# A change to a kernel

A Trainium2 kernel in raw Bass. Each change is traced through the code before it is run; then its result is given, and at the end why.

## The inputs

From the reference program:

~~~python
D_MODEL = 1024
BATCH = 1
SEQ = 2048
DEPTH = 1
DEC_BATCH = 8
DEC_SEQ = 8
PAST_LEN = 4096
PAGE_SIZE = 128
MIX_WIDTH = D_MODEL
ATT_HEADS = 8
ATT_KV_HEADS = 2
ATT_HEAD_DIM = 64
ATT_GROUP = ATT_HEADS // ATT_KV_HEADS
WINDOW = 128
ATT_BLOCK = WINDOW
ATT_SCALE = ATT_HEAD_DIM ** -0.5
ML_HEADS = 4
ML_V_DIM = 128
ML_QK_DIM = 64
ML_CHUNK = 64
ML_SCALE = ML_QK_DIM ** -0.5
D_FF = 2816
CONV_W = 3
EPS = 1e-6
ATT_Q_W = ATT_HEADS * ATT_HEAD_DIM
ATT_KV_W = ATT_KV_HEADS * ATT_HEAD_DIM
ML_QK_W = ML_HEADS * ML_QK_DIM
ML_V_W = ML_HEADS * ML_V_DIM
IN_WIDTH = ATT_Q_W + 2 * ATT_KV_W + 2 * ML_QK_W + 2 * ML_V_W + 2 * ML_HEADS
kernel_name = "hymba_swa_sink_mlstm_convffn_step"
_drawn_inputs = setup_inputs
def setup_inputs(seed: int = 0) -> dict:
    key = jax.random.key(seed)
    ks = jax.random.split(key, 24)
    f32 = jnp.float32
    nrm = lambda k, shape, s: jax.random.normal(k, shape, f32) * s
    b_gates = jnp.concatenate([
        nrm(ks[11], (DEPTH, ML_HEADS), 0.1),
        3.0 + nrm(ks[12], (DEPTH, ML_HEADS), 0.5)], axis=-1)
    return {
        "x_prompt": nrm(ks[0], (BATCH, SEQ, D_MODEL), 1.0),
        "x_sample": nrm(ks[1], (DEC_BATCH, DEC_SEQ, D_MODEL), 1.0),
        "cache_attn_k": nrm(ks[2], (DEPTH, DEC_BATCH, WINDOW, ATT_KV_HEADS, ATT_HEAD_DIM), 1.0),
        "cache_attn_v": nrm(ks[3], (DEPTH, DEC_BATCH, WINDOW, ATT_KV_HEADS, ATT_HEAD_DIM), 1.0),
        "state_mlstm_C": nrm(ks[4], (DEPTH, DEC_BATCH, ML_HEADS, ML_V_DIM, ML_QK_DIM), 0.1),
        "state_mlstm_n": nrm(ks[5], (DEPTH, DEC_BATCH, ML_HEADS, ML_QK_DIM), 0.1),
        "state_mlstm_m": nrm(ks[6], (DEPTH, DEC_BATCH, ML_HEADS), 1.0),
        "cache_ffn_conv": nrm(ks[7], (DEPTH, DEC_BATCH, CONV_W - 1, D_FF), 1.0),
        "norm_mix_w": 1.0 + nrm(ks[8], (DEPTH, D_MODEL), 0.02),
        "w_in": nrm(ks[9], (DEPTH, D_MODEL, IN_WIDTH), D_MODEL ** -0.5),
        "b_gates": b_gates,
        "q_norm_w": 1.0 + nrm(ks[13], (DEPTH, ATT_HEAD_DIM), 0.02),
        "k_norm_w": 1.0 + nrm(ks[14], (DEPTH, ATT_HEAD_DIM), 0.02),
        "sinks": nrm(ks[15], (DEPTH, ATT_HEADS), 0.5),
        "ml_norm_w": 1.0 + nrm(ks[16], (DEPTH, ML_V_W), 0.02),
        "w_out": nrm(ks[17], (DEPTH, MIX_WIDTH, D_MODEL), MIX_WIDTH ** -0.5),
        "norm_ffn_w": 1.0 + nrm(ks[18], (DEPTH, D_MODEL), 0.02),
        "w_ffn_in": nrm(ks[19], (DEPTH, D_MODEL, 2 * D_FF), D_MODEL ** -0.5),
        "conv_w": nrm(ks[20], (DEPTH, CONV_W, D_FF), CONV_W ** -0.5),
        "conv_b": nrm(ks[21], (DEPTH, D_FF), 0.02),
        "w_down": nrm(ks[22], (DEPTH, D_FF, D_MODEL), D_FF ** -0.5),
    }
def setup_inputs(seed=0):
    import zlib
    import numpy as np
    out = dict(_drawn_inputs(seed))
    spreads = {}
    factors = {'q_norm_w': 8.0,
     'k_norm_w': 2.9,
     'sinks': 64.0,
     'ml_norm_w': 6.984,
     'norm_ffn_w': 2.904,
     'conv_b': 5.636}
    for name, (base, spread) in spreads.items():
        noise = np.random.default_rng([zlib.crc32(name.encode()), seed]).standard_normal(out[name].shape)
        drawn = base * np.exp(spread * noise) if base else spread * noise
        out[name] = __import__('jax').numpy.asarray(drawn.astype(out[name].dtype))
    for name, factor in factors.items():
        out[name] = (out[name] * factor).astype(out[name].dtype)
    return out
~~~

## The kernel

This version passes the check below. Parts that the changes do not touch are left out, as marked.

~~~python
from contextlib import ExitStack
import concourse.bass as bass
from concourse import mybir
F32 = mybir.dt.float32
F32R = mybir.dt.float32r
ALU = mybir.AluOpType
ACT = mybir.ActivationFunctionType
AX = mybir.AxisListType.X
P = 128
D = 1024
KC = D // P
SEQ = 2048
NT = SEQ // P
SB, ST = 8, 8
NS = SB * ST
HQ, HKV, HD = 8, 2, 64
GQ = HQ // HKV
WIN = 128
MH, MQK, MV = 4, 64, 128
MVE = MV + 1
FF = 2816
# ... lines 22 to 24 left out
ATT_SCALE = HD ** -0.5
# ... lines 26 to 29 left out
KVW = HKV * HD
# ... lines 31 to 51 left out
def wait(eng, sem, value):
    if isinstance(value, int) and value <= 0:
        return
    eng.wait_ge(sem, value)
# ... lines 56 to 58 left out
    def mark(self, ins):
        ins.then_inc(self.sem, 1)
    def wait(self, eng, tile, step=None):
        step = self.per - 1 if step is None else step
        wait(eng, self.sem, self.per * tile.n + step + 1)
# ... lines 64 to 66 left out
    def mark(self, dma, tile):
        dma.then_inc(self.sems[tile.p], 16)
    def wait(self, eng, tile):
        wait(eng, self.sems[tile.p], 16 * self.per * (tile.h + 1))
# ... lines 71 to 94 left out
def tiles_loop(eng, step, first, last, peel=14):
# ... lines 96 to 102 left out
class Weight:
# ... lines 104 to 112 left out
    def load(self, sp, columns):
        self.loads = 2 * 16 * len(columns)
        for c in range(KC):
            at = 0
            for src in columns:
                n = src.shape[-1]
                sp.dma_start(self.raw[:, c, at:at + n], src[c * P:(c + 1) * P, :]).then_inc(self.landed[c // 2], 16)
# ... lines 120 to 129 left out
    def round(self, nc, act, chunks=range(KC)):
        for c in chunks:
            act.wait_ge(self.landed[c // 2], self.loads)
            nc.scalar.activation(self.hi[:, c, :], self.raw[:, c, :], ACT.Copy).then_inc(self.rounded, 1)
    def subtract(self, nc, dve, chunks=range(KC)):
        for c in chunks:
            dve.wait_ge(self.rounded, c + 1)
            nc.vector.tensor_tensor(self.lo[:, c, :], self.raw[:, c, :], self.hi[:, c, :].bitcast(F32),
                                    ALU.subtract).then_inc(self.split, 1)
class MlstmStart:
# ... lines 140 to 143 left out
        self.z_ready = ahead.steps("ml_z_ready", ML_G)
# ... lines 145 to 153 left out
    def project(self, nc, pe, bank, g):
# ... lines 155 to 157 left out
        if g >= 2:
            self.z_ready.wait(pe, t, g - 2)
# ... lines 160 to 170 left out
def store_os(sp, o_dram, start):
    for kv in range(HKV):
        for bq in range(2):
            for b4 in range(4):
                tok = SEQ + (bq * 4 + b4) * ST
                sp.dma_start(o_dram[tok:tok + ST, kv * GQ * HD:(kv + 1) * GQ * HD].rearrange("t (j d) -> j t d", j=GQ),
                             start.os[b4 * 32:(b4 + 1) * 32, 2 * kv + bq, :]).then_inc(start.os_out, 16)
# ... lines 178 to 187 left out
class OutStart:
# ... lines 189 to 214 left out
    def load_x(self, sp, p, ins):
        src = ins["x_sample"].rearrange("b t d -> (b t) d") if p.sample else ins["x_prompt"][0, p.row:p.row + P, :]
        self.x_in.mark(sp.dma_start(self.x1[0:p.rows, p.p, :], src), p)
# ... lines 218 to 220 left out
    def round_w(self, nc, act, chunks):
        for c in chunks:
            act.wait_ge(self.w_landed[c // 2], 32)
            nc.scalar.activation(self.w_hi[:, c, :], self.w_raw[:, c, :], ACT.Copy).then_inc(self.w_rounded, 1)
    def split_w(self, nc, dve, chunks):
        for c in chunks:
            dve.wait_ge(self.w_rounded, c + 1)
            nc.vector.tensor_tensor(self.w_lo[:, c, :], self.w_raw[:, c, :], self.w_hi[:, c, :].bitcast(F32), ALU.subtract).then_inc(self.w_ready, 1)
    def turn_o(self, nc, pe, banks, ident):
        p = Position(0)
        self.o_in.wait(pe, p)
        for b in range(2):
            for c in range(4):
                ins_ = nc.tensor.transpose(banks[b][:, c * P:(c + 1) * P], self.o[:, 0, (b * 4 + c) * P:(b * 4 + c + 1) * P], ident[:, :])
            self.o_turned.mark(ins_)
    def round_o(self, nc, act, banks):
        p = Position(0)
        for b in range(2):
            self.o_turned.wait(act, p, b)
            self.o_rounded.mark(nc.scalar.activation(self.o_hi[0][:, b * 512:(b + 1) * 512], banks[b][:, :], ACT.Copy))
    def split_o(self, nc, dve, banks):
        p = Position(0)
        for b in range(2):
            self.o_rounded.wait(dve, p, b)
            at = slice(b * 512, (b + 1) * 512)
            self.o_split.mark(nc.vector.tensor_tensor(self.o_lo[0][:, at], banks[b][:, :], self.o_hi[0][:, at].bitcast(F32), ALU.subtract))
# ... lines 247 to 255 left out
class Constants:
    def __init__(self, nc, C, ins, k):
        self.nc, self.C, self.ins = nc, C, ins
# ... lines 259 to 262 left out
    def load(self, sp):
        nc, C, ins, landed = self.nc, self.C, self.ins, self.landed
        for dst, src in (
# ... lines 266 to 269 left out
        ):
            sp.dma_start(dst[:, :], src).then_inc(landed, 16)
        with nc.allow_non_contiguous_dma(reason="a few gate biases and sinks"):
            for g, dst in enumerate((C["bias_i"], C["bias_f"])):
                sp.dma_start(dst[0:MH, :], ins["b_gates"][0, g * MH:(g + 1) * MH].rearrange("(h a) -> h a", a=1)).then_inc(landed, 16)
            sp.dma_start(C["sink_rows"][0:GQ, :], ins["sinks"][0, :].rearrange("(k j) -> j k", j=GQ)).then_inc(landed, 16)
# ... lines 276 to 279 left out
    def select(self, pool, out, pattern, base, mult, fill, op=ALU.not_equal, in_=None):
# ... lines 281 to 283 left out
    def build_first(self, pool):
        nc, C = self.nc, self.C
        self.done(nc.gpsimd.memset(C["ident"][:], 0.0))
        self.done(nc.gpsimd.memset(C["mhalf"][:], -0.5))
        self.select(pool, C["ident"][:, :], [[-1, P]], 0, 1, 1.0)
    FIRST = 3
    ALL = 26
    def build_rest(self, pool):
        nc, C = self.nc, self.C
        for buf in (C["mask"], C["cap"], C["sel_head"], C["sel_t"], C["sel_j"], C["mask_s8"], C["blk"], C["cap64"]):
# ... lines 294 to 304 left out
        self.select(pool, C["sel_t"][:, :].rearrange("k (b t) -> k b t", t=ST), [[0, P // ST], [-1, ST]], 0, 1, 1.0)
        self.select(pool, C["sel_j"][:, :].rearrange("k (a j t) -> k a j t", j=GQ, t=ST), [[0, P // 32], [-1, GQ], [0, ST]], 0, 1, 1.0)
        self.select(pool, C["mask_s8"][:, :], [[1, WIN + ST]], 0, -1, NEG, op=ALU.is_gt)
        self.select(pool, C["mask_s8"][:, :], [[-1, WIN + ST]], WIN, 1, NEG, op=ALU.is_ge)
# ... lines 309 to 312 left out
def attention(nc, C, bank, ins, outs, h_dram, o_dram, w, start, load_ahead):
    with ExitStack() as ctx:
        k = Stage(nc, ctx, "att")
        const = Constants(nc, C, ins, k)
        next_w = start.w
        w.use(k, "w")
        k.sb("w_rest", [P, KC * (next_w.width - 2 * w.width)])
# ... lines 320 to 332 left out
        qss = k.sb("qss", [P, HQ + HKV])
        qvar = k.sb("qvar", [P, HQ + HKV])
        qr = k.sb("qr", [P, HQ + HKV])
# ... lines 336 to 352 left out
        ck = k.sb("ck", [P, SB, KVW])
        cv = k.sb("cv", [P, SB, KVW])
        ckT = k.sb("ckT", [P, SB, WIN + ST])
        vnew = k.sb("vnew", [ST, SB, KVW])
        qTs = k.sb("qTs", [P, SB, GQ * ST])
        mask_s = k.sb("mask_s", [P, WIN + ST])
        sink_s = k.sb("sink_s", [P, HKV])
        ss = k.sb("ss", [P, 4, WIN + ST])
        stat = k.sb("stat", [P, 8, 4])
# ... lines 362 to 375 left out
        z_ready = k.steps("z_ready", 2)
# ... lines 377 to 383 left out
        qk_turned = k.steps("qk_turned", 2)
        q_kept = k.steps("q_kept")
        k_kept = k.steps("k_kept")
# ... lines 387 to 392 left out
        p_kept_a = k.steps("p_kept_a", 2)
        p_kept_v = k.steps("p_kept_v", 2)
# ... lines 395 to 400 left out
        samp = Tile(0, NT)
        s_in, sT_done, s_mask, s_keep, s_score, s_dve, s_act, s_turn, s_pv, s_os = (
            k.sem(n) for n in ("s_in", "s_turned", "s_mask", "s_keep", "s_score", "s_dve", "s_act", "s_turn", "s_pv", "s_os"))
# ... lines 404 to 412 left out
        def _(sp):
# ... lines 414 to 419 left out
            def store_h(t):
                h_split.wait(sp, t)
                cols = slice(0, D)
                if t.c == NT:
                    for part, src in ((0, h_hi), (1, h_lo)):
                        h_out.mark(sp.dma_start(h_dram[NT, :, part, :].rearrange("p (c r) -> p c r", c=KC)[:, :, 0:NS],
                                                src[:, t.p, :].bitcast(F32).rearrange("p (c r) -> p c r", c=KC)[:, :, 0:NS]), t)
# ... lines 427 to 437 left out
            def load_caches():
                sp.dma_start(ck[:, :, :], ins["cache_attn_k"][0].rearrange("b s k d -> s b (k d)")).then_inc(s_in, 16)
                sp.dma_start(cv[:, :, :], ins["cache_attn_v"][0].rearrange("b s k d -> s b (k d)")).then_inc(s_in, 16)
                for b_ in range(SB):
                    for cache, out in ((ins["cache_attn_k"], outs["k_sample"]), (ins["cache_attn_v"], outs["v_sample"])):
                        sp.dma_start(out[0, b_, 0:WIN - ST].rearrange("s k d -> s (k d)"),
                                     cache[0, b_, ST:WIN].rearrange("s k d -> s (k d)")).then_inc(s_out, 16)
            def period(t):
                static = isinstance(t.i, int)
                load_x(t + 2) if not (static and t.c + 2 > NT) else None
                if static and t.c == 0:
                    store_h(t)
                store_h(t + 1)
                if static and t.c == 0:
                    load_caches()
                if static and t.c == 1:
                    load_ahead(sp)
                if not (static and t.c < 2):
# ... lines 456 to 462 left out
            z_ready.wait(sp, samp)
            for b_ in range(SB):
                sp.dma_start(vnew[:, b_, :], z[b_ * ST:(b_ + 1) * ST, samp.p, QW + KVW:ATT_W]).then_inc(s_vnew, 16)
# ... lines 466 to 470 left out
            for b_ in range(SB):
                sp.dma_start(outs["v_sample"][0, b_, WIN - ST:WIN].rearrange("s k d -> s (k d)"),
                             z[b_ * ST:(b_ + 1) * ST, samp.p, QW + KVW:ATT_W]).then_inc(s_out, 16)
            qk_normed.wait(sp, samp)
            for b_ in range(SB):
                sp.dma_start(outs["k_sample"][0, b_, WIN - ST:WIN].rearrange("s k d -> s (k d)"),
                             kn_s[b_ * ST:(b_ + 1) * ST, :]).then_inc(s_out, 16)
# ... lines 478 to 485 left out
        def _(pe):
            def turn_h(t):
                r = rows(t)
                x_normed.wait(pe, t)
                for b in range(2):
                    if b == 0:
                        q_kept.wait(pe, t - 2)
                    elif not (isinstance(t.i, int) and t.c < 2):
                        z_ready.wait(pe, t - 1, 0)
                    h_split.wait(pe, t - 1, b)
                    for c in range(4):
                        ins_ = nc.tensor.transpose(h_bank(t, b)[:, c * P:c * P + r],
                                                   hn[0:r, (b * 4 + c) * P:(b * 4 + c + 1) * P], C["ident"][0:r, 0:r])
                    h_turned.mark(ins_)
            def project(t, g, chunks=range(KC)):
# ... lines 501 to 504 left out
                z_ready.wait(pe, t - 1, g)
# ... lines 506 to 513 left out
            def turn_p(t, first=False, banks=range(4)):
                for b in banks:
                    s_exp.wait(pe, t, b // 2)
                    for hh in range(2):
                        h = 2 * b + hh
                        for part in ((1,) if first else (0, 1)):
                            at = hh * 256 + part * P
                            ins_ = nc.tensor.transpose(bank[4 + b][:, at:at + P],
                                                       s[:, h * 256 + part * P:h * 256 + (part + 1) * P], C["ident"][:, :])
                    p_turned.mark(ins_)
            def turn_qk(t):
# ... lines 525 to 527 left out
                for j in range(GQ):
                    ins_ = nc.tensor.transpose(bank[2][:, j * P:j * P + r], qn[0:r, j * P:(j + 1) * P], C["ident"][0:r, 0:r])
                qk_turned.mark(ins_)
                o_ready.wait(pe, t - 2)
                qk_turned.mark(nc.tensor.transpose(bank[3][:, 0:r], kn[0:r, :], C["ident"][0:r, 0:r]))
            def values(t, first=False):
                p_kept_a.wait(pe, t)
                p_kept_v.wait(pe, t)
                v_kept.wait(pe, t)
                k_kept.wait(pe, t + 1)
                for h in range(HQ):
                    kv = h // GQ
                    if not first:
                        nc.tensor.matmul(bank[3][:, h * HD:(h + 1) * HD], pT[:, h * 256:h * 256 + P],
                                         v[:, 1 - t.p, kv * HD:(kv + 1) * HD], start=True, stop=False)
                    ins_ = nc.tensor.matmul(bank[3][:, h * HD:(h + 1) * HD], pT[:, h * 256 + P:(h + 1) * 256],
                                            v[:, t.p, kv * HD:(kv + 1) * HD], start=first, stop=True)
                pv.mark(ins_)
            def scores(t, first=False):
                q_kept.wait(pe, t)
                k_kept.wait(pe, t)
                for b in range(4):
                    if b < 2:
                        p_kept_a.wait(pe, t - 1, b)
                    else:
                        p_kept_v.wait(pe, t - 1, b - 2)
                    for hh in range(2):
                        h = 2 * b + hh
                        half, j = h // GQ, h % GQ
                        part = slice(half * HD, (half + 1) * HD)
                        for pr in ((1,) if first else (0, 1)):
                            keys = kT[part, t.p if pr else 1 - t.p, :]
# ... lines 560 to 565 stand in the diff
            turn_h(Tile(0, 1))
            project(Tile(0, 0), 0, range(4, KC))
            project(Tile(0, 0), 1)
            pe.wait_ge(const.built, const.ALL)
            def period(t):
                static = isinstance(t.i, int)
                project(t + 1, 0)
                turn_qk(t)
                if not (static and t.c == 0):
                    turn_p(t - 1, first=static and t.c == 1, banks=range(2))
                project(t + 1, 1, range(4))
                if not (static and t.c == 0):
                    turn_p(t - 1, first=static and t.c == 1, banks=range(2, 4))
# ... lines 579 to 617 stand in the diff
            for g in range(4):
                nc.tensor.transpose(bank[6][:, g * P:(g + 1) * P], ss[:, g, 0:WIN], C["ident"][:, :])
                ins_ = nc.tensor.transpose(bank[7][0:ST, g * P:(g + 1) * P], ss[:, g, WIN:WIN + ST], C["ident"][:, :])
            ins_.then_inc(s_turn, 1)
            start.project(nc, pe, bank, 1)
            pe.wait_ge(s_dve, 9)
            pe.wait_ge(s_vnew, 16 * SB)
            o_ready.wait(pe, last)
            for g in range(4):
                kv, bq = g // 2, g % 2
                for b4 in range(4):
                    b_ = bq * 4 + b4
                    out = bank[3][b4 * 32:(b4 + 1) * 32, g * HD:(g + 1) * HD]
                    nc.tensor.matmul(out, psT[:, g, b4 * 32:(b4 + 1) * 32], cv[:, b_, kv * HD:(kv + 1) * HD], start=True, stop=False)
                    ins_ = nc.tensor.matmul(out, psnT[:, g, b4 * 32:(b4 + 1) * 32], vnew[:, b_, kv * HD:(kv + 1) * HD],
# ... lines 633 to 637 left out
        def _(act):
# ... lines 639 to 644 left out
            def round_h(t):
# ... lines 646 to 648 left out
                for b in range(2):
                    h_turned.wait(act, t, b)
                    src = h_bank(t, b)[:, :].rearrange("p (c r) -> p c r", c=4)[:, :, 0:r]
                    dst = h_hi[:, t.p, b * 512:(b + 1) * 512].rearrange("p (c r) -> p c r", c=4)[:, :, 0:r]
                    h_rounded.mark(nc.scalar.activation(dst, src, ACT.Copy))
            def keep_z(t, g):
# ... lines 655 to 661 left out
                z_ready.mark(nc.scalar.activation(z[0:r, t.p, lo:hi], bank[g][0:r, 0:hi - lo], ACT.Copy))
            def keep_q(t):
                qk_turned.wait(act, t, 0)
                scored.wait(act, t - 1)
                q_kept.mark(nc.scalar.activation(qT[:, :], bank[2][:, :], ACT.Copy))
# ... lines 667 to 671 left out
                    ins_ = nc.scalar.activation(s[:, h * 256:(h + 1) * 256], s[:, h * 256:(h + 1) * 256], ACT.Exp,
                                                bias=neg_m[:, h:h + 1], accum_out=ssum[:, h:h + 1])
                    if h == 6:
                        nc.scalar.activation(esink[:, :], sink_m[:, :], ACT.Exp)
                    if h % 4 == 3:
                        s_exp.mark(ins_)
            def keep_p(t, first=False):
                for b in range(2):
                    p_turned.wait(act, t, b)
                    pv.wait(act, t - 1)
                    parts = slice(1, 2) if first else slice(0, 2)
# ... lines 683 to 688 stand in the diff
            round_h(Tile(0, 0))
            w.round(nc, act, range(2, 4))
            round_h(Tile(0, 1))
            w.round(nc, act, range(4, KC))
            keep_z(Tile(0, 0), 0)
            keep_z(Tile(0, 0), 1)
            def period(t):
                static = isinstance(t.i, int)
                ahead = not (static and t.c + 2 > NT)
                if ahead:
                    square_x(t + 2)
                keep_z(t + 1, 0)
                keep_q(t)
                if not (static and t.c == 0):
                    keep_p(t - 1, first=static and t.c == 1)
                keep_z(t + 1, 1)
                if ahead:
# ... lines 706 to 719 stand in the diff
            for g in range(4):
                nc.scalar.activation(ss[:, g, :], ss[:, g, :], ACT.Exp, bias=stat[:, 2, g:g + 1],
                                     accum_out=stat[:, 4, g:g + 1]).then_inc(s_act, 1)
            nc.scalar.activation(stat[:, 5, :], stat[:, 3, :], ACT.Exp).then_inc(s_act, 1)
            for g in range(ML_G):
                start.keep_z(nc, act, bank, g)
        @block.vector
        def _(dve):
            def var_x(t):
                r = rows(t)
                x_square.wait(dve, t)
                x_rstd.wait(dve, t - 1)
                x_var.mark(nc.vector.tensor_scalar(xvar[0:r, :], xss[0:r, t.p:t.p + 1], 1.0 / D, EPS, ALU.mult, ALU.add))
# ... lines 733 to 738 left out
            def split_h(t):
                r = rows(t)
                for b in range(2):
                    h_rounded.wait(dve, t, b)
                    src = h_bank(t, b)[:, :].rearrange("p (c r) -> p c r", c=4)[:, :, 0:r]
                    hi = h_hi[:, t.p, b * 512:(b + 1) * 512].rearrange("p (c r) -> p c r", c=4)[:, :, 0:r]
                    dst = h_lo[:, t.p, b * 512:(b + 1) * 512].rearrange("p (c r) -> p c r", c=4)[:, :, 0:r]
                    h_split.mark(nc.vector.tensor_tensor(dst, src, hi.bitcast(F32), ALU.subtract))
            def sum_z(t):
                r = rows(t)
                z_square.wait(dve, t)
                z_sum.mark(nc.vector.reduce_sum(qss[0:r, :], zz[0:r, :].rearrange("p (h d) -> p h d", d=HD), axis=AX))
            def var_z(t):
                r = rows(t)
                z_sum.wait(dve, t)
                z_rstd.wait(dve, t - 1)
                z_var.mark(nc.vector.tensor_scalar(qvar[0:r, :], qss[0:r, :], 1.0 / HD, EPS, ALU.mult, ALU.add))
            def scale_z(t):
                r = rows(t)
                z_rstd.wait(dve, t)
                qk_normed.wait(dve, t - 1)
                z_scaled.mark(nc.vector.tensor_tensor(
                    qu[0:r, :].rearrange("p (h d) -> p h d", d=HD),
                    z[0:r, t.p, 0:QW + KVW].rearrange("p (h d) -> p h d", d=HD),
                    qr[0:r, :].unsqueeze(2).broadcast_to([r, HQ + HKV, HD]), ALU.mult))
            def keep_k(t):
                qk_turned.wait(dve, t, 1)
                k_kept.mark(nc.vector.tensor_copy(kT[:, t.p, :], bank[3][:, 0:P]))
            def keep_p(t, first=False):
                for b in range(2, 4):
                    p_turned.wait(dve, t, b)
                    pv.wait(dve, t - 1)
                    parts = slice(1, 2) if first else slice(0, 2)
                    dst = pT[:, b * 512:(b + 1) * 512].rearrange("p (h a r) -> p h a r", h=2, a=2)[:, :, parts, :]
                    src = bank[4 + b][:, :].rearrange("p (h a r) -> p h a r", h=2, a=2)[:, :, parts, :]
                    p_kept_v.mark(nc.vector.tensor_copy(dst, src))
            def keep_o(t):
                pv.wait(dve, t)
                o_out.wait(dve, t - 2)
                s_den.wait(dve, t)
# ... lines 779 to 785 stand in the diff
                    dst, src, msk = s[:, b * 512:(b + 1) * 512], bank[4 + b][:, :], C["mask"][:, :]
                    if first:
                        dst, src, msk = (a.rearrange("p (h a r) -> p h a r", h=2, a=2)[:, :, 1, :] for a in (dst, src, msk))
# ... lines 789 to 798 stand in the diff
                    s_stats.mark(nc.vector.reduce_max(
                        smax[:, hs], s[:, (b - 1) * 512:(b + 1) * 512].rearrange("p (h r) -> p h r", h=4), axis=AX))
                    s_stats.wait(dve, t, 2 * (b - 1))
                    s_stats.mark(nc.vector.tensor_tensor(m[:, hs], smax[:, hs], C["sinks"][:, hs], ALU.max))
                    s_stats.wait(dve, t, 2 * (b - 1) + 1)
                    s_stats.mark(nc.vector.tensor_tensor(sink_m[:, hs], C["sinks"][:, hs], m[:, hs], ALU.subtract))
                    s_stats.mark(nc.vector.tensor_scalar(neg_m[:, hs], m[:, hs], -1.0, None, ALU.mult))
            def denominators(t):
                s_exp.wait(dve, t)
                s_den.mark(nc.vector.tensor_tensor(den[:, :], ssum[:, :], esink[:, :], ALU.add))
                s_den.wait(dve, t, 0)
                s_den.mark(nc.vector.reciprocal(rden[:, :], den[:, :]))
            def keep_cache():
                nc.vector.memset(stat[:, 0, :], 0.0).then_inc(s_keep, 1)
                nc.vector.memset(stat[:, 1, :], 0.0).then_inc(s_keep, 1)
                nc.vector.memset(stat[:, 6, :], 0.0).then_inc(s_keep, 1)
# ... lines 815 to 821 stand in the diff
            norm_x(Tile(0, 0))
            var_x(Tile(0, 1))
            w.subtract(nc, dve, range(2))
            split_h(Tile(0, 0))
            norm_x(Tile(0, 1))
            w.subtract(nc, dve, range(2, 4))
            split_h(Tile(0, 1))
            w.subtract(nc, dve, range(4, KC))
            dve.wait_ge(const.built, const.ALL)
            dve.wait_ge(const.landed, const.loads)
            sum_z(Tile(0, 0))
            var_z(Tile(0, 0))
            scale_z(Tile(0, 0))
            def period(t):
                static = isinstance(t.i, int)
                ahead = not (static and t.c + 2 > NT)
                if ahead:
                    var_x(t + 2)
                if ahead:
                    norm_x(t + 2)
                keep_k(t)
                if not (static and t.c == 0):
# ... lines 844 to 879 stand in the diff
            dve.wait_ge(s_act, 6)
            nc.vector.tensor_tensor(stat[:, 6, :], stat[:, 4, :], stat[:, 5, :], ALU.add).then_inc(s_dve, 1)
            dve.wait_ge(s_dve, 6)
            nc.vector.reciprocal(stat[:, 7, :], stat[:, 6, :]).then_inc(s_dve, 1)
            dve.wait_ge(s_turn, 1)
            nc.vector.tensor_copy(psT[:, :, :], bank[6][:, :].rearrange("p (g r) -> p g r", g=4)).then_inc(s_dve, 1)
            nc.vector.tensor_copy(psnT[:, :, :], bank[7][0:ST, :].rearrange("p (g r) -> p g r", g=4)).then_inc(s_dve, 1)
            dve.wait_ge(s_pv, 1)
            dve.wait_ge(s_dve, 9)
            nc.vector.tensor_tensor(os_[:, :, :], bank[3][:, 0:4 * HD].rearrange("p (g d) -> p g d", g=4),
                                    stat[:, 7, :].unsqueeze(2).broadcast_to([P, 4, HD]), ALU.mult).then_inc(s_os, 1)
        @block.gpsimd
        def _(pool):
# ... lines 893 to 897 left out
            def keep_v(t):
                r = rows(t)
                z_ready.wait(pool, t, 1)
                pv.wait(pool, t - 1)
                v_kept.mark(nc.gpsimd.tensor_tensor(v[0:r, t.p, :], z[0:r, t.p, QW + KVW:ATT_W], C["ones"][0:r, 0:KVW], ALU.mult))
            def square_z(t):
                r = rows(t)
                z_ready.wait(pool, t, 1)
# ... lines 906 to 913 left out
            def weigh_qk(t):
                r = rows(t)
                z_scaled.wait(pool, t)
                qk_turned.wait(pool, t - 1)
                qk_normed.mark(nc.gpsimd.tensor_tensor(
                    qn[0:r, :].rearrange("p (j k d) -> p k j d", k=HKV, d=HD),
                    qu[0:r, 0:QW].rearrange("p (k j d) -> p k j d", k=HKV, d=HD),
                    C["q_norm"][0:r, :].unsqueeze(1).unsqueeze(1).broadcast_to([r, HKV, GQ, HD]), ALU.mult))
                qk_normed.mark(nc.gpsimd.tensor_tensor(
                    key_rows(t)[0:r, :].rearrange("p (h d) -> p h d", d=HD), qu[0:r, QW:QW + KVW].rearrange("p (h d) -> p h d", d=HD),
                    C["k_norm"][0:r, :].unsqueeze(1).broadcast_to([r, HKV, HD]), ALU.mult))
# ... lines 925 to 933 left out
            def period(t):
                static = isinstance(t.i, int)
                if not (static and t.c + 2 > NT):
# ... lines 937 to 939 left out
                if static and t.c == NT - 1:
                    qk_turned.wait(pool, t)
# ... lines 942 to 945 left out
def mlstm(nc, C, bank, ins, outs, h_dram, o_dram, start, first):
# ... lines 947 to 949 left out
    with ExitStack() as ctx:
# ... lines 951 to 991 left out
        h_in, proj, z_ready = start.h_in, start.proj, start.z_ready
# ... lines 993 to 1020 left out
        samp = Tile(0, ML_SAMPLE_AT)
        last = Tile(0, NT)
# ... lines 1023 to 1112 left out
        def _(pe):
            def project(t, g):
# ... lines 1115 to 1117 left out
                z_ready.wait(pe, t - 1 if g < 2 else t, (g - 2) % G)
# ... lines 1119 to 1123 left out
            def turn(t):
                r = rows(t)
                z_ready.wait(pe, t, 1)
                joined.wait(pe, t - 1)
                for n in range(4):
                    ins_ = nc.tensor.transpose(bank[2][:, n * P:n * P + r], z[0:r, t.p, QM + n * P:QM + (n + 1) * P], C["ident"][0:r, 0:r])
                turned.mark(ins_)
                for n in range(2):
                    ins_ = nc.tensor.transpose(bank[3][0:MH, n * P:n * P + r], z[0:r, t.p, n * MH:(n + 1) * MH], C["ident"][0:r, 0:r])
                turned.mark(ins_)
            def middle(t):
# ... lines 1135 to 1150 left out
                for n in range(4):
                    ins_ = nc.tensor.transpose(bank[7][:, n * MH:(n + 1) * MH], R[:, n, :], C["ident"][0:MH, 0:MH])
# ... lines 1153 to 1172 left out
            def turn_states(q):
                for n in range(4):
                    b_, j = (4 * q + n) // 2, (4 * q + n) % 2
                    ins_ = nc.tensor.transpose(bank[5 + q % 2][:, n * P:(n + 1) * P],
                                               C0[:, b_ * MH + 2 * j:b_ * MH + 2 * j + 2, :].rearrange("v h d -> v (h d)"), C["ident"][:, :])
                sig(ins_, "C0_turned")
            def turn_normalisers():
                state.wait(pe, samp - 1)
                for j in range(2):
                    ins_ = nc.tensor.transpose(bank[7][:, j * SB:(j + 1) * SB], n0[:, j * P:(j + 1) * P], C["ident"][0:SB, 0:SB])
# ... lines 1183 to 1191 left out
            def spread_s():
# ... lines 1193 to 1199 left out
                for n in range(4):
                    nc.tensor.transpose(bank[7][0:NS, n * MH:(n + 1) * MH], R[:, n, 0:NS], C["ident"][0:MH, 0:MH])
# ... lines 1202 to 1204 left out
                mid.mark(nc.tensor.transpose(bank[7][0:SB, 16 + MH * SB:16 + MH * SB + MH], sc, C["ident"][0:MH, 0:MH]))
            def inter_s():
                pe.wait_ge(ev["C0_kept"], 4)
                for hd in range(MH):
                    part = slice((hd % 2) * MQK, (hd % 2 + 1) * MQK)
                    for b_ in range(SB):
                        at = (hd // 2) * P + b_ * ST
                        ins_ = nc.tensor.matmul(bank[5 + hd % 2][:, (hd // 2) * NS + b_ * ST:(hd // 2) * NS + (b_ + 1) * ST],
                                                C0T[part, b_, hd // 2, :], q_T[part, at:at + ST], start=True, stop=True)
# ... lines 1214 to 1220 left out
            def sums_s():
# ... lines 1222 to 1228 left out
                for hd in range(MH):
                    ins_ = nc.tensor.transpose(bank[5][0:NS, hd * P:(hd + 1) * P], iT[:, hd, :], C["ident"][:, :])
# ... lines 1231 to 1239 left out
            def turn_prompt_states():
                state.wait(pe, last)
                for j in range(2):
                    for hd in range(2):
                        nc.tensor.transpose(bank[4][:, (2 * j + hd) * P:(2 * j + hd + 1) * P], CT[:, j, hd * MVE:hd * MVE + MV], C["ident"][:, :])\
                            .then_inc(prompt_turned, 1)
            def period(t):
# ... lines 1247 to 1273 left out
                elif isinstance(t.i, int) and t.c == last.c:
                    turn(t)
                    z_ready.wait(pe, last)
# ... lines 1277 to 1293 left out
        def _(act):
# ... lines 1295 to 1303 left out
            def keep_qk(t):
# ... lines 1305 to 1307 left out
                src = bank[2][:, :].rearrange("p (n r) -> p n r", r=P)
# ... lines 1309 to 1327 left out
            def exp_o(t):
                r = rows(t)
                z_ready.wait(act, t)
# ... lines 1331 to 1402 left out
            src = bank[4][:, :].rearrange("p (n r) -> p n r", r=P)
# ... lines 1404 to 1408 left out
        def _(dve):
# ... lines 1410 to 1432 left out
                rows_v.mark(nc.vector.tensor_scalar(dsc[:, :], C["ident"][0:MH, 0:MH], R[:, 1, P - 1:P], None, ALU.mult))
# ... lines 1434 to 1593 left out
            def period(t):
                before = not (isinstance(t.i, int) and t.c == 0)
                ending = isinstance(t.i, int) and t.c == last.c
# ... lines 1597 to 1652 left out
        def _(pool):
            def keep_v(t):
                r = rows(t)
                z_ready.wait(pool, t, 3)
# ... lines 1657 to 1736 left out
KH = KC // 2
# ... lines 1738 to 1744 left out
def late(nc, k, ctx, first, bank, ident, mhalf, ins, outs, o_dram, x1_dram, h2_dram, conv_cols, halo, prompt_state):
# ... lines 1746 to 1900 left out
    def _(sp):
# ... lines 1902 to 1931 left out
        def load_b(u, i):
            src = ins["w_ffn_in"][0].rearrange("(c p) n -> p c n", p=P)[:, :, i * 2 * P + u * FF:i * 2 * P + u * FF + 2 * P]
            sp.dma_start(b_raw[u][:, :].rearrange("p (c n) -> p c n", c=KC), src).then_inc(b_in[u], 16)
# ... lines 1935 to 1947 left out
        def load_next_a(G):
            last = (groups[G.index - 1], NP - 1)
            free = (6, 9, 10, 12, 13, 13, 13) if G.index == 1 else range(7, 14)
            for slot in A_ORDER:
                w_prod(sp, last, free[slot])
                if slot in (A11, A12, A22):
                    part, col = slot != A11, G.base + G.H * (slot == A22)
                    src = h2_dram[:, 0, part * KH:(part + 1) * KH, col:col + G.H]
                else:
                    src = s_slots(G, (S1, S2, S3, S4).index(slot))
                sp.dma_start(A_raw(slot, G), src).then_inc(a_in[slot], 16)
# ... lines 1959 to 2003 left out
        for G in groups:
# ... lines 2005 to 2015 left out
            H = groups[G.index + 1]
# ... lines 2017 to 2043 left out
    def _(pe):
# ... lines 2045 to 2132 left out
        def turn_conv_p():
            w_tail(pe, LAST, 0)
            pe.wait_ge(rows_kept, 2)
            nc.tensor.transpose(bank[3][0:FC * HEAD, 0:P], halo[:, :], ident[:, :]).then_inc(rows_turned, 1)
# ... lines 2137 to 2162 left out
    def _(act):
# ... lines 2164 to 2186 left out
        def round_a(G, n):
# ... lines 2188 to 2192 left out
            nc.scalar.activation(A_hi(slot, G), A_raw(slot, G), ACT.Copy).then_inc(a_rounded, 1)
        def round_b(r, u, q):
# ... lines 2195 to 2201 left out
            nc.scalar.activation(hi, raw, ACT.Copy).then_inc(b_rounded, 1)
        def round_d(r, x):
            w_din(act, r, 15)
            raw, hi, _ = d_parts(r)
            nc.scalar.activation(hi[:, d_half(x)], raw[:, d_half(x)], ACT.Copy).then_inc(d_rounded, 1)
        def round_act(r, x):
# ... lines 2208 to 2212 left out
            nc.scalar.activation(act_hi[:, x, 0:G.TG], t[:, x, 0:G.TG], ACT.Copy).then_inc(act_rounded, 1)
        def round_act_last(q, x):
# ... lines 2215 to 2217 left out
            nc.scalar.activation(act_hi[:, x, lo:hi], t[:, x, lo:hi], ACT.Copy).then_inc(act_rounded, 1)
        def keep_first(r, u, s):
# ... lines 2220 to 2227 left out
            nc.scalar.activation(dst, bank[0][:, 0:G.H], ACT.Copy).then_inc(c_act, 1)
# ... lines 2229 to 2240 left out
        def keep_conv_s():
            act.wait_ge(rows_turned, 1)
            nc.scalar.activation(rows_s[:, 0:2 * P], bank[3][:, 0:2 * P], ACT.Copy).then_inc(rows_kept, 1)
            n = FC * NSC - 2 * P
            nc.scalar.activation(rows_s[0:n, 2 * P:3 * P], bank[3][0:n, 2 * P:3 * P], ACT.Copy).then_inc(rows_kept, 1)
        def keep_conv_p():
            act.wait_ge(rows_turned, 2)
            nc.scalar.activation(rows_p, bank[3][0:FC * HEAD, 0:P], ACT.Copy).then_inc(rows_kept, 1)
# ... lines 2249 to 2321 left out
    def _(dve):
# ... lines 2323 to 2343 left out
        def split_a(G, slot):
            dve.wait_ge(a_rounded, 7 * G.index + A_ORDER.index(slot) + 1)
            nc.vector.tensor_tensor(A_lo(slot, G), A_raw(slot, G), A_hi(slot, G).bitcast(F32), ALU.subtract).then_inc(a_split, 1)
        def split_b(r, u, q):
# ... lines 2348 to 2352 left out
            nc.vector.tensor_tensor(lo, raw, hi.bitcast(F32), ALU.subtract).then_inc(b_split, 1)
        def split_d(r, x):
            w_drnd(dve, r, x)
            raw, hi, lo = d_parts(r)
            nc.vector.tensor_tensor(lo[:, d_half(x)], raw[:, d_half(x)], hi[:, d_half(x)].bitcast(F32), ALU.subtract).then_inc(d_split, 1)
        def split_act(r, x, q=0):
            lo, hi = pieces(r)[q]
            w_arnd(dve, r, 2 * q + x)
            nc.vector.tensor_tensor(act_lo[:, x, lo:hi], t[:, x, lo:hi], act_hi[:, x, lo:hi].bitcast(F32), ALU.subtract).then_inc(act_split, 1)
        def combine(r, u, s):
# ... lines 2363 to 2375 left out
            src = hi_half(G, 0) if s in (0, 1, 3) else dst
            nc.vector.tensor_tensor(dst, bk, src, ALU.add).then_inc(c_dve, 1)
# ... lines 2378 to 2392 left out
        def add(r, n):
# ... lines 2394 to 2400 left out
            nc.vector.tensor_tensor(sl, bank[8 - RING + N % RING][0:rows, :], sl, ALU.add).then_inc(added, 1)
# ... lines 2402 to 2451 left out
        def turn_over(G):
            H = groups[G.index + 1]
# ... lines 2454 to 2492 left out
    def _(pool):
# ... lines 2494 to 2503 left out
        def pair_s(p):
# ... lines 2505 to 2513 left out
            nc.gpsimd.tensor_tensor(s1, a21, a22, ALU.add).then_inc(s_made, 1)
            w_s_made(pool, p.pair, 0)
            nc.gpsimd.tensor_tensor(s2, s1, a11, ALU.subtract).then_inc(s_made, 1)
            nc.gpsimd.tensor_tensor(s3, a11, a21, ALU.subtract).then_inc(s_made, 1)
            w_s_made(pool, p.pair, 1)
            nc.gpsimd.tensor_tensor(s4, a12, s2, ALU.subtract).then_inc(s_made, 1)
        def sums_b(r, u):
# ... lines 2521 to 2525 left out
            nc.gpsimd.tensor_tensor(tt(T3), b(1, 1), b(0, 1), ALU.subtract).then_inc(b_summed, 1)
            w_summed(pool, r, 4 * u)
            nc.gpsimd.tensor_tensor(b(0, 1), b(0, 1), b(0, 0), ALU.subtract).then_inc(b_summed, 1)
            w_summed(pool, r, 4 * u + 1)
            nc.gpsimd.tensor_tensor(tt(T2), b(1, 1), b(0, 1), ALU.subtract).then_inc(b_summed, 1)
            w_summed(pool, r, 4 * u + 2)
            nc.gpsimd.tensor_tensor(tt(T4), b(1, 0), tt(T2), ALU.subtract).then_inc(b_summed, 1)
# ... lines 2533 to 2600 left out
def trunk_step(nc, ins, outs, h_dram, o_dram, x1_dram, h2_dram):
    rows = SB * (CW - 1)
    with ExitStack() as outer:
        def kept(name, shape):
            return outer.enter_context(nc.sbuf_tensor(name, shape, F32))
        ident = kept("ident", [P, P])
        mhalf = kept("mhalf", [P, HQ + HKV])
        bank = [outer.enter_context(nc.psum_tensor(f"bank{b}", [P, 512], F32)) for b in range(8)]
# ... lines 2609 to 2613 left out
        first = OutStart(nc, late_stage, base)
# ... lines 2615 to 2639 left out
def kernel(**inputs):
# ... lines 2641 to 2655 left out
    h2_dram = nc.dram_tensor("h2_parts", (P, 2, KC, SEQ + NS), F32, kind="Internal").ap()
# ... lines 2657 to 2659 left out
~~~

## The check

Each version is built for the chip and then run in the instruction-level simulator with its race detector on. The run must end, and the outputs must be finite and agree with the reference within bounds. A version can fail by a data race, a semaphore race, a deadlock, NaN or inf, wrong values, a read of memory that it has not written, or a refusal by the build. The simulator fills memory that was never written with NaN and refuses most reads of bytes that still belong to an earlier tile. The race detector takes semaphore waits and drains, with what follows from them, as order. Queue order serves between TensorE's matmuls and transposes, except in the row-tile case below; on another engine it does not order a compute instruction's write after an earlier compute instruction's read, whatever the distance. It also counts as data races, when nothing orders them, two engines on one PSUM bank and 32-partition quadrant, reads included; two matmuls from different row tiles of one tiling mode into one bank and quadrant; and two Pool instructions in which different Q7 cores both read or both write the same 16 partitions, the cores being counted from each operand's start partition. A wait on an engine's compute instruction covers its earlier compute instructions. Most reads of SBUF or PSUM bytes last written under another tensor's name are refused, padding included.

## Change 1, to the kernel above

~~~diff
--- before.py
+++ after.py
@@ -560,6 +560,13 @@
                             ins_ = nc.tensor.matmul(bank[4 + b][:, hh * 256 + pr * P:hh * 256 + (pr + 1) * P],
                                                     qT[part, j * P:(j + 1) * P], keys, start=True, stop=True)
                     scored.mark(ins_)
+            def turn_caches():
+                pe.wait_ge(s_in, 32)
+                for b in range(2):
+                    z_ready.wait(pe, samp, b)
+                    for c in range(4):
+                        ins_ = nc.tensor.transpose(bank[b][:, c * P:(c + 1) * P], ck[:, b * 4 + c, :], C["ident"][:, :])
+                    ins_.then_inc(sT_done, 1)
             pe.wait_ge(const.built, const.FIRST)
             turn_h(Tile(0, 0))
             project(Tile(0, 0), 0, range(4))
@@ -579,39 +586,35 @@
                 project(t + 1, 1, range(4, KC))
                 if not (static and t.c + 2 > NT):
                     turn_h(t + 2)
+                else:
+                    turn_caches()
                 if not (static and t.c == 0):
                     values(t - 1, first=static and t.c == 1)
                 scores(t, first=static and t.c == 0)
             tiles_loop(pe, period, 0, NT)
             last = Tile(0, NT - 1)
-            pe.wait_ge(s_in, 32)
-            for b in range(2):
-                z_ready.wait(pe, samp, b)
-                for c in range(4):
-                    ins_ = nc.tensor.transpose(bank[b][:, c * P:(c + 1) * P], ck[:, b * 4 + c, :], C["ident"][:, :])
-                ins_.then_inc(sT_done, 1)
             qk_normed.wait(pe, samp)
             o_ready.wait(pe, last - 1)
             for j in range(GQ):
                 ins_ = nc.tensor.transpose(bank[2][:, j * P:j * P + NS], qn[0:NS, j * P:(j + 1) * P], C["ident"][0:NS, 0:NS])
             qk_turned.mark(ins_)
             qk_turned.mark(nc.tensor.transpose(bank[3][:, 0:NS], kn_s[:, :], C["ident"][0:NS, 0:NS]))
-            turn_p(last)
-            p_kept_v.wait(pe, last)
-            nc.tensor.matmul(bank[7][:, 0:WIN + ST], C["sel_t"][:, :], C["mask_s8"][:, :], start=True, stop=True)
-            nc.tensor.matmul(bank[7][:, 256:256 + HKV], C["sel_j"][:, :], C["sink_rows"][:, :], start=True, stop=True).then_inc(s_mask, 1)
+            nc.tensor.matmul(bank[3][:, P:P + WIN + ST], C["sel_t"][:, :], C["mask_s8"][:, :], start=True, stop=True)
+            nc.tensor.matmul(bank[3][:, 384:384 + HKV], C["sel_j"][:, :], C["sink_rows"][:, :], start=True, stop=True).then_inc(s_mask, 1)
             pe.wait_ge(s_keep, 5)
             pe.wait_ge(s_act, 1)
             k_kept.wait(pe, samp)
-            p_kept_a.wait(pe, last)
             for g in range(4):
                 kv, bq = g // 2, g % 2
                 part = slice(kv * HD, (kv + 1) * HD)
                 for b4 in range(4):
-                    ins_ = nc.tensor.matmul(bank[4 + kv][b4 * 32:(b4 + 1) * 32, bq * 256:bq * 256 + WIN + ST],
+                    ins_ = nc.tensor.matmul(bank[kv][b4 * 32:(b4 + 1) * 32, bq * 256:bq * 256 + WIN + ST],
                                             qTs[part, bq * 4 + b4, :], ckT[part, bq * 4 + b4, :], start=True, stop=True)
             ins_.then_inc(s_score, 1)
+            turn_p(last)
+            pe.wait_ge(s_keep, 7)
             values(last)
+            pe.wait_ge(s_dve, 1)
             start.project(nc, pe, bank, 0)
             pe.wait_ge(s_act, 6)
             pe.wait_ge(s_keep, 7)
@@ -683,6 +686,12 @@
                     dst = pT[:, b * 512:(b + 1) * 512].rearrange("p (h a r) -> p h a r", h=2, a=2)[:, :, parts, :]
                     src = bank[4 + b][:, :].rearrange("p (h a r) -> p h a r", h=2, a=2)[:, :, parts, :]
                     p_kept_a.mark(nc.scalar.activation(dst, src, ACT.Copy))
+            def keep_q_samples():
+                qk_turned.wait(act, samp, 0)
+                src = bank[2][:, :].rearrange("p (j r) -> p j r", j=GQ)[:, :, 0:NS].rearrange("p j (b t) -> p b j t", t=ST)
+                for b_ in range(SB):
+                    ins_ = nc.scalar.activation(qTs[:, b_, :].rearrange("p (j t) -> p j t", j=GQ), src[:, b_], ACT.Copy)
+                ins_.then_inc(s_act, 1)
             square_x(Tile(0, 0))
             square_x(Tile(0, 1))
             w.round(nc, act, range(2))
@@ -706,14 +715,10 @@
                     round_h(t + 2)
                 else:
                     next_w.round(nc, act, range(3))
+                    keep_q_samples()
                 exps(t)
             tiles_loop(act, period, 0, NT)
             last = Tile(0, NT - 1)
-            qk_turned.wait(act, samp, 0)
-            src = bank[2][:, :].rearrange("p (j r) -> p j r", j=GQ)[:, :, 0:NS].rearrange("p j (b t) -> p b j t", t=ST)
-            for b_ in range(SB):
-                ins_ = nc.scalar.activation(qTs[:, b_, :].rearrange("p (j t) -> p j t", j=GQ), src[:, b_], ACT.Copy)
-            ins_.then_inc(s_act, 1)
             keep_p(last)
             next_w.round(nc, act, range(3, KC))
             act.wait_ge(s_dve, 5)
@@ -779,7 +784,7 @@
                 o_ready.mark(nc.vector.tensor_tensor(
                     o[:, t.p, :].rearrange("p (h d) -> p h d", d=HD), bank[3][:, :].rearrange("p (h d) -> p h d", d=HD),
                     rden[:, :].unsqueeze(2).broadcast_to([P, HQ, HD]), ALU.mult))
-            def softmax_stats(t, first=False):
+            def softmax_stats(t, first=False, with_z=True):
                 p_turned.wait(dve, t - 1)
                 for b in range(4):
                     scored.wait(dve, t, b)
@@ -789,10 +794,10 @@
                     masked.mark(nc.vector.scalar_tensor_tensor(dst, src, ATT_SCALE, msk, ALU.mult, ALU.add))
                     if b % 2 == 0:
                         continue
-                    if b == 1:
+                    if b == 1 and with_z:
                         sum_z(t + 1)
                         var_z(t + 1)
-                    else:
+                    elif with_z:
                         scale_z(t + 1)
                     hs = slice((b - 1) * 2, (b + 1) * 2)
                     masked.wait(dve, t, b)
@@ -815,7 +820,27 @@
                 for b in range(2):
                     dve.wait_ge(sT_done, b + 1)
                     nc.vector.tensor_copy(ckT[:, b * 4:(b + 1) * 4, 0:WIN], bank[b][:, :].rearrange("p (b s) -> p b s", b=4)).then_inc(s_keep, 1)
-                next_w.subtract(nc, dve, range(1))
+            def stats_samples():
+                qk_turned.wait(dve, samp, 1)
+                k_kept.mark(nc.vector.tensor_copy(ckT[:, :, WIN:WIN + ST], bank[3][:, 0:NS].rearrange("p (b t) -> p b t", t=ST)))
+                dve.wait_ge(s_mask, 1)
+                nc.vector.tensor_copy(mask_s[:, :], bank[3][:, P:P + WIN + ST]).then_inc(s_keep, 1)
+                nc.vector.tensor_copy(sink_s[:, :], bank[3][:, 384:384 + HKV]).then_inc(s_keep, 1)
+                dve.wait_ge(s_score, 1)
+                dve.wait_ge(s_keep, 7)
+                for g in range(4):
+                    src = bank[g // 2][:, (g % 2) * 256:(g % 2) * 256 + WIN + ST]
+                    ins_ = nc.vector.scalar_tensor_tensor(ss[:, g, :], src, ATT_SCALE, mask_s[:, :], ALU.mult, ALU.add)
+                ins_.then_inc(s_dve, 1)
+                dve.wait_ge(s_dve, 1)
+                nc.vector.reduce_max(stat[:, 0, :], ss[:, :, :], axis=AX).then_inc(s_dve, 1)
+                dve.wait_ge(s_dve, 2)
+                sink_g = sink_s[:, :].unsqueeze(2).broadcast_to([P, HKV, 2])
+                four = lambda a: a.rearrange("p (k b) -> p k b", k=HKV)
+                nc.vector.tensor_tensor(four(stat[:, 1, :]), four(stat[:, 0, :]), sink_g, ALU.max).then_inc(s_dve, 1)
+                dve.wait_ge(s_dve, 3)
+                nc.vector.tensor_scalar(stat[:, 2, :], stat[:, 1, :], -1.0, None, ALU.mult).then_inc(s_dve, 1)
+                nc.vector.tensor_tensor(four(stat[:, 3, :]), sink_g, four(stat[:, 1, :]), ALU.subtract).then_inc(s_dve, 1)
             nc.vector.memset(s[:, :], NEG)
             var_x(Tile(0, 0))
             dve.wait_ge(const.mix_in, 16)
@@ -844,36 +869,23 @@
                     keep_p(t - 1, first=static and t.c == 1)
                 if ahead:
                     split_h(t + 2)
+                ending = static and t.c == NT - 1
+                if ending:
+                    keep_cache()
+                    sum_z(samp)
+                    var_z(samp)
+                    next_w.subtract(nc, dve, range(1))
+                    scale_z(samp)
                 if not (static and t.c == 0):
                     keep_o(t - 1)
-                softmax_stats(t, first=static and t.c == 0)
-                if static and t.c == NT - 1:
-                    keep_cache()
+                softmax_stats(t, first=static and t.c == 0, with_z=not ending)
+                if ending:
+                    stats_samples()
                 denominators(t)
             tiles_loop(dve, period, 0, NT)
             last = Tile(0, NT - 1)
-            qk_turned.wait(dve, samp, 1)
-            k_kept.mark(nc.vector.tensor_copy(ckT[:, :, WIN:WIN + ST], bank[3][:, 0:NS].rearrange("p (b t) -> p b t", t=ST)))
             keep_p(last)
             next_w.subtract(nc, dve, range(1, 2))
-            dve.wait_ge(s_mask, 1)
-            nc.vector.tensor_copy(mask_s[:, :], bank[7][:, 0:WIN + ST]).then_inc(s_keep, 1)
-            nc.vector.tensor_copy(sink_s[:, :], bank[7][:, 256:256 + HKV]).then_inc(s_keep, 1)
-            dve.wait_ge(s_score, 1)
-            dve.wait_ge(s_keep, 7)
-            for g in range(4):
-                src = bank[4 + g // 2][:, (g % 2) * 256:(g % 2) * 256 + WIN + ST]
-                ins_ = nc.vector.scalar_tensor_tensor(ss[:, g, :], src, ATT_SCALE, mask_s[:, :], ALU.mult, ALU.add)
-            ins_.then_inc(s_dve, 1)
-            dve.wait_ge(s_dve, 1)
-            nc.vector.reduce_max(stat[:, 0, :], ss[:, :, :], axis=AX).then_inc(s_dve, 1)
-            dve.wait_ge(s_dve, 2)
-            sink_g = sink_s[:, :].unsqueeze(2).broadcast_to([P, HKV, 2])
-            four = lambda a: a.rearrange("p (k b) -> p k b", k=HKV)
-            nc.vector.tensor_tensor(four(stat[:, 1, :]), four(stat[:, 0, :]), sink_g, ALU.max).then_inc(s_dve, 1)
-            dve.wait_ge(s_dve, 3)
-            nc.vector.tensor_scalar(stat[:, 2, :], stat[:, 1, :], -1.0, None, ALU.mult).then_inc(s_dve, 1)
-            nc.vector.tensor_tensor(four(stat[:, 3, :]), sink_g, four(stat[:, 1, :]), ALU.subtract).then_inc(s_dve, 1)
             next_w.subtract(nc, dve, range(2, 3))
             keep_o(last)
             next_w.subtract(nc, dve, range(3, KC))
~~~

### Trace

1. The hunks, in order.
 - PE adds `turn_caches`: it waits `s_in` and `z_ready(samp, b)`, transposes `ck` into banks 0 and 1, and increments `sT_done`.
 - PE calls it in `period` where `turn_h(t + 2)` no longer runs. After the loop, the mask and sink products move from bank 7 to bank 3 (columns 128:264 and 384:386), and the sample scores move from banks 4/5 to 0/1. `turn_p(last)` moves after the scores, and waits on `s_keep` 7 and `s_dve` 1 are added.
 - ACT wraps the `qTs` copies as `keep_q_samples` and runs them before `exps(15)`.
 - DVE `softmax_stats` gains `with_z`. `keep_cache` loses `next_w.subtract(range(1))`. `stats_samples` collects the sample mask, scores and statistics.
 - DVE period 15 runs `keep_cache`, the z work and that subtract before `keep_o(14)`, and runs `stats_samples` before `denominators(15)`.

2. Where does `turn_caches` run? The `else` belongs to `static and t.c + 2 > NT`. At t = 14 this is 16 > 16, false, so `turn_h(16)` runs. At t = 15 it is 17 > 16, true. One run follows, so `sT_done` reaches 2, as `dve.wait_ge(sT_done, b + 1)` needs.

3. Are banks 0 and 1 free by then? Their last contents are the projections of tile 16, evacuated by ACT in `keep_z(16, 0)` and `keep_z(16, 1)`. `z_ready.wait(pe, samp, b)` precedes each group of transposes, so the reads are over. `ck` is covered by `s_in` at 32, two loads of 16. This closes.

4. Does DVE deadlock with `keep_cache` ahead of `keep_o(14)`? `keep_cache` needs PE to pass `turn_caches`, which precedes `values(14)` on PE and asks only for ACT's `keep_z(16, 1)`. ACT reaches that after `keep_p(14)`, fed by `turn_p(14)`. DVE's own `keep_p(14)` is already issued. Then `keep_o(14)` waits `pv(14)` from `values(14)`, which needs `k_kept(15)`, done at the head of the DVE period. No cycle.

5. The z work moves earlier: `sum_z(samp)`, `var_z(samp)`, `scale_z(samp)`. Is `qss` overwritten while `var_z(15)` still reads it? In period 14 `scale_z(15)` waited `z_rstd(15)`, which rests on `z_var(15)`, so that read is complete. `scale_z(samp)` waits `qk_normed(15)` before writing `qu`. The subtract between them needs `w_rounded` 1, which ACT issues in `next_w.round(nc, act, range(3))` before `keep_q_samples`. Pool's order in its period is partly left out, but the z dependencies are the same chain as before. Closes on the printed lines.

6. ACT: `keep_q_samples` waits `qk_turned(samp, 0)`. PE marks it after `scores(15)`, `qk_normed(samp)` and `o_ready(14)`. None of these needs `exps(15)`: `scores(15)` uses `q_kept(15)`, `k_kept(15)` and the `p_kept` marks of tile 14. `turn_p(15)`, which does need `s_exp(15)`, now stands after the sample scores. So ACT gets through, and `s_act` reaches 1. Bank 2 is overwritten only after `q_kept.wait(pe, t)` in `scores(15)`.

7. DVE `stats_samples` on counts: `keep_cache` gives `s_keep` 3 memsets + 2 copies = 5; mask and sink copies make 7. `s_dve` runs 1 (scores), 2 (max), 3, 4, 5, which matches ACT's `act.wait_ge(s_dve, 5)`. `s_score` needs PE past `s_keep` 5, `s_act` 1 and `k_kept(samp)`, and the last is DVE's first copy in `stats_samples`. No cycle. `denominators(15)` comes afterwards and waits `s_exp(15)`, which ACT reaches.

8. Bank 3 around the sample work. Who touches it, and when? PE issues, in order:
 `qk_turned.mark(nc.tensor.transpose(bank[3][:, 0:NS], kn_s[:, :], ...))`
 `nc.tensor.matmul(bank[3][:, P:P + WIN + ST], C["sel_t"][:, :], C["mask_s8"][:, :], ...)`
 `nc.tensor.matmul(bank[3][:, 384:384 + HKV], ...).then_inc(s_mask, 1)`.
 No wait stands between the transpose and the two matmuls. The earlier `o_ready.wait(pe, last - 1)` only covers `keep_o(14)`.
 DVE issues `qk_turned.wait(dve, samp, 1)` and then `tensor_copy(ckT[:, :, WIN:WIN + ST], bank[3][:, 0:NS]...)`. That wait is met when the transpose completes. The copy therefore reads bank 3, partitions 0 to 127, with nothing ordering it against the mask matmul, which writes bank 3 on all 128 partitions.

9. Could something order the two anyway? The copy comes before DVE's `s_mask` wait, so it is not ordered after the matmuls. For the matmuls to follow the copy, PE would need `k_kept(samp)` first, but `k_kept.wait(pe, samp)` stands after both matmuls, behind the waits on `s_keep` and `s_act`. The `s_keep` 5 in front of it comes from `keep_cache`, and is also after the matmuls. So neither direction is ordered.

10. Do disjoint columns save it? 0:64 against 128:264 and 384:386 share no bytes. The Trainium skill's PSUM page states that a TensorE write and a VectorE read in one bank and 32-partition quadrant collide even on disjoint columns, and that the hardware does not arbitrate. The check counts such pairs as data races. Before the change the mask went to bank 7, so that copy had bank 3 without this neighbour. This is a fault.

11. Remaining places. `stats_samples` reads of the mask and sink wait `s_mask`; `values(last)` writes bank 3 only after `s_keep` 7, and `k_kept(samp)` was waited earlier. Sample scores write banks 0 and 1 after `s_keep` 5. Row halves kv = 0 and kv = 1 go to different banks, so no two row tiles share one. Columns bq * 256 + 136 reach at most 392, inside 512. `start.project(nc, pe, bank, 0)` follows `pe.wait_ge(s_dve, 1)`, which covers the score reads. `turn_p(last)` writes banks 4 to 7 after `s_exp`, which follows the `masked` reads. These close.

12. Weighing. No deadlock or count error was found, and operand shapes fit their banks. The one fault is step 8: the `ckT` copy from bank 3 is unordered with the mask and sink matmuls into bank 3. The missing order holds on every schedule, so a detector that works from waits should report it. The forecast is a PSUM bank conflict, a data race.

Verdict before the run: it fails with a data race (chance of passing: 4 in 100).

### Result

The version failed with a data race.

~~~text
PsumBankConflict: PSUM bank conflict (core 0): DVE READ(bank3) and the earlier PE WRITE(bank3) both use PSUM bank 3, partitions 0-31, and nothing orders them: the earlier instruction is PE instruction #1759 and engine DVE is only synchronized with PE instructions through #1757.
Prior Instruction I-1140 :  PE Matmult out=[dt.float32@bank3_set+384:[[512, 128], [1, 2]]] in=[dt.float32@sink_rows_set:[[2, 4], [1, 2]], dt.float32@sel_j_set:[[128, 4], [1, 128]]] start_tensor_calc=True stop_tensor_calc=True tile_size=(32, 128) tile_position=(0, 0)  update:S[att_s_mask]++1
Current Instruction I-2184 : DVE TensorCopy wait:S[att_qk_turned]>=34 out=[dt.float32@att_ckT_set+128:[[1088, 128], [136, 8], [1, 8]]] in=[dt.float32@bank3_set:[[512, 128], [1, 64]]]  update:S[att_k_kept]++1
  Fi
~~~

## Trying a fix

Step 8 found it: PE #1759 is the sink matmul, #1758 the mask matmul, and #1757 the transpose marking `att_qk_turned` to 34, which DVE's copy awaits. The message is cut at "Fi". PE must wait for `k_kept(samp)` before both matmuls; no other printed place has this slip.

~~~diff
--- before.py
+++ after.py
@@ -600,9 +600,9 @@
             qk_turned.mark(ins_)
             qk_turned.mark(nc.tensor.transpose(bank[3][:, 0:NS], kn_s[:, :], C["ident"][0:NS, 0:NS]))
+            k_kept.wait(pe, samp)
             nc.tensor.matmul(bank[3][:, P:P + WIN + ST], C["sel_t"][:, :], C["mask_s8"][:, :], start=True, stop=True)
             nc.tensor.matmul(bank[3][:, 384:384 + HKV], C["sel_j"][:, :], C["sink_rows"][:, :], start=True, stop=True).then_inc(s_mask, 1)
             pe.wait_ge(s_keep, 5)
             pe.wait_ge(s_act, 1)
-            k_kept.wait(pe, samp)
             for g in range(4):
                 kv, bq = g // 2, g % 2
~~~

`k_kept(samp)` is marked by the copy itself, so both matmuls follow its read of bank 3. DVE needs only `values(14)`, `scores(15)`, ACT's statistics-free work and the transpose to reach it, all ahead of the new wait, so no cycle appears. No count changes, and the sample scores stay behind the same wait. What remains is a fault that the first message hid, chiefly in the left-out Pool order or `start.project`; that weighs little. Chance of passing: 90 in 100.

The patched version passed the check.

The run confirms that `k_kept(samp)` ahead of both products cures the conflict on bank 3 and closes no cycle in the simulator; the patched version was not run on a chip. It gives up the overlap of the products with DVE's work up to the `ckT` copy. The forecast's "DVE needs only" is false: `keep_cache` also waits `sT_done`, and `scale_z(samp)` waits `z_rstd`, whose marks stand in left-out lines. Its remark on Pool order was a guess at left-out lines.

## Why change 1 failed

The check counts one bank and quadrant, not bytes, and the Trainium skill's PSUM page says a TensorE write and a VectorE read collide there even on disjoint columns. In the original kernel the products went to bank 7, out of that copy's way.

On a chip, by the same page, overlap raises `PSUM_COLLISION` and can spoil the data read. No chip run was made.

The trace in hindsight. Steps 8 to 10 decided it. Two side statements are false. Step 4 says `turn_caches` "asks only for ACT's `keep_z(16, 1)`"; it also waits `s_in` 32 and `z_ready(samp, 0)`. Step 5 says the subtract "needs `w_rounded` 1"; `subtract` belongs to `Weight` and waits `self.rounded`, while `w_rounded` is used by `OutStart`. Neither changes a verdict. Step 5 leaned on Pool code partly left out. The patched version's pass supports the no-deadlock findings of steps 4, 6 and 7 in the simulator, since it keeps that order apart from the earlier `k_kept(samp)` wait on PE.

To carry over. When a matmul product is moved to another PSUM bank, list the other engines' reads and writes in the same bank and 32-partition quadrants, and require that each is ordered before or after the product, even where the columns are disjoint.
